# A change to a kernel

A Trainium2 kernel in raw Bass. Each change is traced through the code before it is run; then its result is given, and at the end why.

## The inputs

From the reference program:

~~~python
D_MODEL = 1024
BATCH = 1
SEQ = 512
DEPTH = 2
DEC_BATCH = 1
DEC_SEQ = 32
PAST_LEN = 256
CHUNK = 64
A_PAST_CHUNKS = 8
N_HEADS_A = 8
HEAD_DIM_A = 64
REL_MIN = -(CHUNK - 1)
REL_MAX = 2 * CHUNK
N_REL = REL_MAX - REL_MIN + 1
N_HEADS_B = 4
HEAD_K_B = 64
HEAD_V_B = 128
GATE_RANK = 16
GATE_NORM = 16.0
CONV_W = 31
D_FF = 4 * D_MODEL
N_AB_LAYERS = (DEPTH + 1) // 2
N_C_LAYERS = DEPTH // 2
EPS = 1e-6
WA = N_HEADS_A * HEAD_DIM_A
KB = N_HEADS_B * HEAD_K_B
VB = N_HEADS_B * HEAD_V_B
P_AB = 3 * WA + 2 * KB + 2 * VB + GATE_RANK
kernel_name = "chunk_band_gla_conformer_hybrid_step"
_drawn_inputs = setup_inputs
def setup_inputs(seed: int = 0) -> dict:
    key = jax.random.key(seed)
    ks = jax.random.split(key, 32)
    def nrm(k, shape, scale):
        return jax.random.normal(k, shape, jnp.float32) * scale
    la_len = min(A_PAST_CHUNKS * CHUNK, PAST_LEN)
    return {
        "x_prompt": nrm(ks[0], (BATCH, SEQ, D_MODEL), 1.0),
        "x_sample": nrm(ks[1], (DEC_BATCH, DEC_SEQ, D_MODEL), 1.0),
        "cache_a_k": nrm(ks[2], (N_AB_LAYERS, DEC_BATCH, la_len, N_HEADS_A, HEAD_DIM_A), 1.0),
        "cache_a_v": nrm(ks[3], (N_AB_LAYERS, DEC_BATCH, la_len, N_HEADS_A, HEAD_DIM_A), 1.0),
        "state_b": nrm(ks[4], (N_AB_LAYERS, DEC_BATCH, N_HEADS_B, HEAD_K_B, HEAD_V_B), 0.5),
        "cache_c": nrm(ks[5], (N_C_LAYERS, DEC_BATCH, CONV_W - 1, D_MODEL), 0.5),
        "norm_mix_g": 1.0 + nrm(ks[6], (DEPTH, D_MODEL), 0.02),
        "norm_ffn_g": 1.0 + nrm(ks[7], (DEPTH, D_MODEL), 0.02),
        "w_in_ab": nrm(ks[8], (N_AB_LAYERS, D_MODEL, P_AB), D_MODEL ** -0.5),
        "a_q_norm_g": 1.0 + nrm(ks[9], (N_AB_LAYERS, HEAD_DIM_A), 0.02),
        "a_k_norm_g": 1.0 + nrm(ks[10], (N_AB_LAYERS, HEAD_DIM_A), 0.02),
        "a_rel_bias": nrm(ks[11], (N_AB_LAYERS, N_HEADS_A, N_REL), 0.5),
        "b_gate_w_up": nrm(ks[12], (N_AB_LAYERS, GATE_RANK, KB), GATE_RANK ** -0.5),
        "b_gate_b": nrm(ks[13], (N_AB_LAYERS, KB), 0.1),
        "b_out_norm_g": 1.0 + nrm(ks[14], (N_AB_LAYERS, HEAD_V_B), 0.02),
        "w_out_ab": nrm(ks[15], (N_AB_LAYERS, D_MODEL, D_MODEL), D_MODEL ** -0.5),
        "c_w_pw1": nrm(ks[16], (N_C_LAYERS, D_MODEL, 2 * D_MODEL), D_MODEL ** -0.5),
        "c_b_pw1": nrm(ks[17], (N_C_LAYERS, 2 * D_MODEL), 0.02),
        "c_w_dw": nrm(ks[18], (N_C_LAYERS, CONV_W, D_MODEL), CONV_W ** -0.5),
        "c_b_dw": nrm(ks[19], (N_C_LAYERS, D_MODEL), 0.02),
        "c_ln_g": 1.0 + nrm(ks[20], (N_C_LAYERS, D_MODEL), 0.02),
        "c_ln_b": nrm(ks[21], (N_C_LAYERS, D_MODEL), 0.02),
        "c_w_pw2": nrm(ks[22], (N_C_LAYERS, D_MODEL, D_MODEL), D_MODEL ** -0.5),
        "c_b_pw2": nrm(ks[23], (N_C_LAYERS, D_MODEL), 0.02),
        "w_ffn_up": nrm(ks[24], (DEPTH, D_MODEL, D_FF), D_MODEL ** -0.5),
        "w_ffn_down": nrm(ks[25], (DEPTH, D_FF, D_MODEL), D_FF ** -0.5),
    }
def setup_inputs(seed=0):
    import zlib
    import numpy as np
    out = dict(_drawn_inputs(seed))
    spreads = {}
    factors = {'a_q_norm_g': 111.813,
     'b_out_norm_g': 16.531,
     'c_b_dw': 3.75,
     'c_ln_g': 141.157,
     'c_ln_b': 126.556,
     'c_b_pw2': 96.759,
     'norm_ffn_g': 5.043,
     'a_rel_bias': 4.889}
    for name, (base, spread) in spreads.items():
        noise = np.random.default_rng([zlib.crc32(name.encode()), seed]).standard_normal(out[name].shape)
        drawn = base * np.exp(spread * noise) if base else spread * noise
        out[name] = __import__('jax').numpy.asarray(drawn.astype(out[name].dtype))
    for name, factor in factors.items():
        out[name] = (out[name] * factor).astype(out[name].dtype)
    return out
~~~

## The kernel

This version passes the check below. Parts that the changes do not touch are left out, as marked.

~~~python
from contextlib import ExitStack
import concourse.bass as bass
from concourse import mybir
F32 = mybir.dt.float32
F32R = mybir.dt.float32r
ACT = mybir.ActivationFunctionType
ALU = mybir.AluOpType
AX = mybir.AxisListType
P = 128
D = 1024
KT = D // P
SEQ, DEC = 512, 32
TOK = SEQ + DEC
HALF = TOK // 2
TT = SEQ // P
NF = 4 * D // D
CHUNK = 64
HA, DA = 8, 64
HB, DKB, DVB = 4, 64, 128
PAST = 256
NREL = 192
RANK = 16
CONV = 31
PAD = CONV - 1
CW = SEQ + PAD + DEC + 2
PE_TAPS = 10
# ... lines 27 to 29 left out
U_IN, U_OUT, U_FFN0 = 0, 12, 16
U_PW1 = U_FFN0 + 8 * NF
U_PW2 = U_PW1 + 8
# ... lines 33 to 35 left out
X_MIX0, X_CAT, X_FFN0, X_MIX1, X_PW2, X_FFN1 = (8 * n for n in range(6))
V_MIX, V_FFN, V_B1, V_BDW, V_LNG, V_LNB, V_B2, V_GB, V_ON, V_QG, V_KG = 0, 16, 32, 48, 56, 64, 72, 80, 82, 83, 84
V_N = 85
T_Q, T_K, T_V, T_QB, T_KB, T_VB, T_GB = 0, 4, 8, 12, 14, 16, 20
N_PROJ = 24
def tile0(u):
    return 8 + 2 * u + (2 if u >= U_PW2 else 0)
def levels():
    return [64 >> n for n in range(7)]
def hybrid_kernel(nc, x_prompt, x_sample, cache_a_k, cache_a_v, state_b, cache_c, norm_mix_g, norm_ffn_g,
# ... lines 46 to 50 left out
    def sb(stack, name, shape, dt=F32):
        return stack.enter_context(nc.sbuf_tensor(name, shape, dt))
    def sem(name):
        return ctx.enter_context(nc.semaphore(name))
    resid = sb(ctx, "resid", [P, KT, TOK])
# ... lines 56 to 58 left out
    ident = sb(ctx, "ident", [P, P])
# ... lines 60 to 64 left out
    vec_rows = sb(ctx, "vec_rows", [V_N, P])
    vecs = sb(ctx, "vecs", [P, V_N])
    g_qk = sb(ctx, "g_qk", [P, 8])
    eps = sb(ctx, "eps", [P, 1])
    w_dw = sb(ctx, "w_dw", [P, KT, CONV])
    w_dw_h = sb(ctx, "w_dw_h", [P, KT, PE_TAPS], F32R)
    w_dw_l = sb(ctx, "w_dw_l", [P, KT, PE_TAPS])
    cc_T = sb(ctx, "cc_T", [P, KT, PAD])
# ... lines 73 to 76 left out
    sumsq = sb(ctx, "sumsq", [P, TOK])
    rstd = sb(ctx, "rstd", [P, CW])
    xn = sb(ctx, "xn", [P, 3, TOK])
    small = sb(ctx, "small", [P, 16])
# ... lines 81 to 88 stand in the diff
        x_rows = sb(over, "x_rows", [P, TT + 1, D])
        dw_rows = sb(over, "dw_rows", [CONV, D])
        cc_rows = sb(over, "cc_rows", [PAD, D])
    with ExitStack() as over:
        v_rows = sb(over, "v_rows", [P, TT + 1, HA * DA])
        vb_rows = sb(over, "vb_rows", [P, TT + 1, HB * DVB])
        with ExitStack() as att:
            k_rows = sb(att, "k_rows", [P, TT + 1, HA * DA])
            ck_T = sb(att, "ck_T", [P, 4, PAST])
        kd = sb(over, "kd", [P, 2, TOK])
        qe = sb(over, "qe", [P, 2, TOK])
        kd_rows = sb(over, "kd_rows", [P, TT + 1, HB * DKB])
    with ExitStack() as over:
        masked = sb(over, "masked", [P, 2, 8, P])
        pair = sb(over, "pair", [P, 2, P])
    with ExitStack() as over:
        sb(over, "under_x", [P, 2, KT, TOK])
        with ExitStack() as mix:
            proj = sb(mix, "proj", [P, N_PROJ, TOK])
            lr = sb(mix, "lr", [RANK, TOK])
            with ExitStack() as part:
                qk_sq = sb(part, "qk_sq", [P, 8, TOK])
                wlr = sb(part, "wlr", [P, KT, RANK])
                wlr_h = sb(part, "wlr_h", [P, KT, P], F32R)
                wlr_l = sb(part, "wlr_l", [P, KT, P], F32R)
            with ExitStack() as part:
                ck_rows = sb(part, "ck_rows", [P, 2, HA * DA])
                cv_rows = sb(part, "cv_rows", [P, 2, HA * DA])
                bias = sb(part, "bias", [P, 2, 512])
# ... lines 118 to 123 left out
            rel = sb(mix, "rel", [HA, NREL])
            rel_u = sb(mix, "rel_u", [HA, 1, 640])
        with ExitStack() as mix:
# ... lines 127 to 131 left out
            with ExitStack() as part:
                diag_h = sb(part, "diag_h", [P, 2, PE_TAPS, P], F32R)
                diag_l = sb(part, "diag_l", [P, 2, PE_TAPS, P], F32R)
# ... lines 135 to 140 stand in the diff
    rel_dram = nc.dram_tensor("rel_scratch", (HA, P, 640), F32, kind="Internal").ap()
    def slot(m):
        return ps[:, 2 * m:2 * m + 2, 0:HALF]
    def flat(m):
        return ps[:, 2 * m:2 * m + 2, :].rearrange("p a b -> p (a b)")
    def halves(ap):
        return ap.rearrange("p (a t) -> p a t", a=2)
    def sum_ps(n, w=HALF):
        return ps[:, 4 + 2 * n:6 + 2 * n, 0:w]
    def frames(c):
        return slice(c * P, c * P + (P if c < TT else DEC))
# ... lines 152 to 162 stand in the diff
    slot_free = [sem("slot_free0"), sem("slot_free1")]
    sq_ready, sumsq_step, ms_ready, std_ready, rstd_ready = (sem(n) for n in (
        "sq_ready", "sumsq_step", "ms_ready", "std_ready", "rstd_ready"))
# ... lines 166 to 172 stand in the diff
        "lr_done", "lr_ready", "gate_done", "gate_abs", "gate_min", "gate_ln", "bt_ready", "eb_ready"))
    rows_T = sem("rows_T")
    rows_out = [sem("rows_out_a"), sem("rows_out_v")]
    silu_done = sem("silu_done")
    score_done, score_read, nmax_ready, exp_done, prob_ready, probT_done, probT_ready, o_done, o_copied = (
        sem(n) for n in ("score_done", "score_read", "nmax_ready", "exp_done", "prob_ready", "probT_done",
                         "probT_ready", "o_done", "o_copied"))
    lev_diff, lev_exp, lev_ready, kd_diff, kd_exp, kd_ready, kd_T, kd_rows_ready = (sem(n) for n in (
        "lev_diff", "lev_exp", "lev_ready", "kd_diff", "kd_exp", "kd_ready", "kd_T", "kd_rows_ready"))
    pairs_done, masked_done, pair_ready, kv_done, state_ready, ob_done, ob_ready = (sem(n) for n in (
# ... lines 183 to 185 left out
        sem(n) for n in ("w_dw_hi", "w_dw_lo", "glu_hi", "glu_lo", "diag_ready", "taps_done"))
    glu_edges, conv_step, conv_ready, cvmean, cv_centred, cv_sq, cv_var, cv_std, cv_norm, cv_silu = (
        sem(n) for n in ("glu_edges", "conv_step", "conv_ready", "cvmean", "cv_centred", "cv_sq",
                         "cv_var", "cv_std", "cv_norm", "cv_silu"))
# ... lines 190 to 199 left out
    def rows_group(g):
        if g < 15:
            c, kind = g // 3, g % 3
            M = width(c)
# ... lines 204 to 220 left out
        def stream(u0, units, source, first=False):
# ... lines 222 to 228 left out
        def columns(w, at=0):
# ... lines 230 to 251 left out
    def _(pool):
        steps = [0]
        def own(ins):
            ins.then_inc(p_step, 1)
            steps[0] += 1
            pool.wait_ge(p_step, steps[0])
# ... lines 258 to 265 left out
        own(pool.affine_select(out=ident[:], in_=ident[:], compare_op=ALU.not_equal, fill=1.0, base=0,
                               pattern=[[-1, P]], channel_multiplier=1))
# ... lines 268 to 271 left out
        for n, s in enumerate(levels()):
# ... lines 273 to 275 left out
            own(pool.affine_select(out=second, in_=second, compare_op=ALU.is_ge, fill=0.0, base=0,
                                   pattern=[[-2 * s, na], [0, s]], channel_multiplier=1))
            own(pool.affine_select(out=second, in_=second, compare_op=ALU.is_ge, fill=0.0, base=s - 1,
                                   pattern=[[2 * s, na], [0, s]], channel_multiplier=-1))
        pool.affine_select(out=masks[:, 7, :], in_=masks[:, 7, :], compare_op=ALU.not_equal, fill=DKB ** -0.5,
                           base=0, pattern=[[-1, P]], channel_multiplier=1).then_inc(consts, 1)
        pool.wait_ge(rel_built, 3)
        pool.dma_start(rel_dram, rel_u[:].to_broadcast((HA, P, 640))).then_inc(rel_stored, 16)
        pool.wait_ge(rel_stored, 16)
        def sum_squares(n, k, parity, first):
            pool.wait_ge(sq_ready, k + (8 * n + 1))
            if first:
                pool.tensor_copy(sumsq[:], sq[:, parity, 0:TOK]).then_inc(sumsq_step, 1)
            else:
                pool.wait_ge(sumsq_step, k + 8 * n)
                pool.tensor_tensor(sumsq[:], sumsq[:], sq[:, parity, 0:TOK], ALU.add).then_inc(sumsq_step, 1)
        def sum_all(n):
# ... lines 293 to 295 left out
            with pool.Fori(1, KT // 4) as i:
                for q in range(4):
                    sum_squares(n, i * 4 + q, q % 2, False)
        for k in range(KT):
            sum_squares(0, k, k % 2, k == 0)
        pool.wait_ge(qk_norm, 10)
        pool.wait_ge(lr_done, 1)
        pool.dma_start(ck_rows[:], cache_a_k[0, 0].rearrange("(a p) h d -> p a (h d)", p=P)).then_inc(late_landed, 16)
        pool.dma_start(cv_rows[:], cache_a_v[0, 0].rearrange("(a p) h d -> p a (h d)", p=P)).then_inc(late_landed, 16)
        def load_bias(h):
            src = bass.AP(tensor=rel_dram.tensor, offset=h * P * 640 + P - 1, ap=[[640 - 1, P], [1, 512]])
            pool.dma_start(bias[:, h % 2, :], src).then_inc(bias_landed, 16)
            pool.wait_ge(bias_landed, 16 * (h + 1))
            pool.memset(bias[0:CHUNK, h % 2, 512 - CHUNK:512], NEG).then_inc(bias_ready, 1)
# ... lines 310 to 313 left out
        for rows, prompt, sample in ((k_rows, ak_prompt, ak_sample), (v_rows, av_prompt, av_sample)):
# ... lines 315 to 336 left out
    def _(act):
        steps = [0]
        def own(ins):
            ins.then_inc(a_step, 1)
# ... lines 341 to 349 stand in the diff
                act.dma_start(vec_rows[at:at + 1, b * DA:(b + 1) * DA], src).then_inc(rows_landed, 16)
        act.dma_start(wlr[:], w_view(w_in_ab[0])[:, :, N_PROJ * P:N_PROJ * P + RANK]).then_inc(rows_landed, 16)
        act.dma_start(dw_rows[:], c_w_dw[0]).then_inc(rows_landed, 16)
        act.dma_start(cc_rows[:], cache_c[0, 0]).then_inc(rows_landed, 16)
        act.dma_start(gate_w[:], b_gate_w_up[0]).then_inc(rows_landed, 16)
        act.dma_start(rel[:], a_rel_bias[0]).then_inc(rows_landed, 16)
        act.dma_start(state_s[:], state_b[0, 0].rearrange("(a b) k v -> (b k) a v", b=2)).then_inc(rows_landed, 16)
        def split_hi(u, i, d):
            s = d % 2
            act.wait_ge(w_landed[s], i * 16 + 16 * (u // 2 + d // 2 + 1))
# ... lines 360 to 367 stand in the diff
        def square(n, k, parity, ready, at):
            act.wait_ge(ready, at)
            if not (n == 0 and isinstance(k, int) and k < 2):
                act.wait_ge(sumsq_step, k + (8 * n - 1))
            act.activation(sq[:, parity, 0:TOK], resid_tile(k), ACT.Square).then_inc(sq_ready, 1)
# ... lines 373 to 408 stand in the diff
        act.activation(proj[:, T_GB:T_GB + 4, :], proj[:, T_GB:T_GB + 4, :], ACT.Silu).then_inc(silu_done, 1)
        for g in range(0, 17, 2):
            act.wait_ge(rows_T, g + 1)
            dst, src = rows_group(g)
            act.activation(dst, src, ACT.Copy).then_inc(rows_out[0], 1)
# ... lines 414 to 482 left out
        for k in range(KT):
            if k < 4:
# ... lines 485 to 488 left out
                src = proj[:, T_Q + k, :]
            else:
# ... lines 491 to 509 stand in the diff
            return evacuate
        def ffn(layer, u0, last):
# ... lines 512 to 518 stand in the diff
                    last(u)
        ffn(0, U_FFN0, lambda u: phase(u, 4, squares_of(2, u)))
        norm(2, X_MIX1)
        def gate(i, s):
            m = i * 2 + s
            act.wait_ge(taps_done, m + 1)
            for t in range(PE_TAPS):
                for part, w in ((diag_h, w_dw_h[:].bitcast(F32)), (diag_l, w_dw_l[:])):
                    w = w.rearrange("p k c -> p (k c)")
                    ins = act.activation(part[:, s, t, :], ident[:], ACT.Identity,
                                         scale=w[:, bass.ds(m * PE_TAPS + t, 1)])
            ins.then_inc(diag_ready, 1)
            act.wait_ge(gemm_done, i * 4 + (tile0(U_PW1 + s) + 1))
            act.activation(halves(sig[:, s, :]), slot(0), ACT.Sigmoid,
                           bias=vecs[:, bass.ds(i * 2 + (V_B1 + 8 + s), 1)]).then_inc(slot_free[0], 1)
# ... lines 534 to 548 left out
        act.activation(rstd[:].rearrange("p (a t) -> p a t", a=2), sum_ps(1, CW // 2), ACT.Sqrt,
                       bias=eps[:, 0:1]).then_inc(cv_std, 1)
        for k in range(KT):
            act.wait_ge(cv_norm, k + 1)
            if k >= 3:
                act.wait_ge(xl_ready, X_PW2 + k - 2)
            for to, of in ((slice(0, SEQ), slice(0, SEQ)), (slice(SEQ, TOK), slice(SEQ + PAD, SEQ + PAD + DEC))):
                ins = act.activation(xn[:, k % 3, to], cv[:, k, of], ACT.Silu, scale=vecs[:, V_LNG + k:V_LNG + k + 1],
                                     bias=vecs[:, V_LNB + k:V_LNB + k + 1])
# ... lines 558 to 566 stand in the diff
                    if u + 2 * i + s + 1 < U_END:
                        split_hi(u, i, s + 1)
                    for m in range(2):
# ... lines 570 to 574 left out
                        act.activation(y_rows[:, k % 2, 0:TT, :], b[:, 0:SEQ].rearrange("p (c f) -> p c f", f=P),
                                       ACT.Copy).then_inc(y_stage, 1)
                        act.activation(y_rows[0:DEC, k % 2, TT, :], b[0:DEC, 512:512 + P], ACT.Copy)\
                            .then_inc(y_stage, 1)
# ... lines 579 to 593 stand in the diff
            for c in range(TT + 1):
                if k == 0:
                    pe.wait_ge(x_landed[c], 16)
                M = width(c)
# ... lines 598 to 603 stand in the diff
            return ins
        def norm(n):
            pe.wait_ge(sumsq_step, 8 * (n + 1))
            mean_of(sum_ps(0), sumsq, mean_d).then_inc(ms_ready, 1)
        def tile(s, m, xh, xl, ready=None):
            for k in range(KT):
# ... lines 610 to 612 left out
                for q, (a, b) in enumerate(((w_h, xh), (w_h, xl), (w_l, xh))):
                    for t in range(2):
# ... lines 615 to 639 stand in the diff
        project(4, 8, x_h, x_l, before=qk_mean)
        pe.wait_ge(wlr_lo, 1)
        pe.wait_ge(qk_std, 8)
# ... lines 643 to 683 left out
        def turn(n):
            M = width(n % 5)
# ... lines 686 to 717 left out
        for n in range(2):
            pe.wait_ge(kd_ready, n + 1)
            for c in range(TT + 1):
                M = width(c)
# ... lines 722 to 726 left out
        def pairs(m):
            h, c, b = head_of(m)
            M = width(c)
# ... lines 730 to 739 left out
        def outputs(m):
            h, c, b = head_of(m)
            M = width(c)
# ... lines 743 to 761 left out
        for h in range(HB):
# ... lines 763 to 765 left out
            if h >= 2:
                pe.wait_ge(ob_std, h - 1)
# ... lines 768 to 779 stand in the diff
                    project(u, 4, hid_h[c % 2], hid_l[c % 2])
                else:
                    last(u, hid_h[c % 2], hid_l[c % 2])
        ffn(0, U_FFN0, X_FFN0, lambda u, h, l: project(u, 4, h, l))
        norm(2)
        def gated(i, d):
            s = d % 2
            pe.wait_ge(w_lo, i * 2 + (U_PW1 + d + 1))
            for m in range(2):
                pe.wait_ge(slot_free[m], i * 2 + tile0(U_PW1 + d) // 2)
                first = isinstance(i, int) and i + d + m == 0
# ... lines 791 to 823 left out
        for n in range(2):
            at = SEQ if n == 0 else SEQ + PAD + DEC
            for k in range(KT):
                ins = pe.transpose(flat(n)[0:PAD, k * P:(k + 1) * P], glu[:, k, at:at + PAD], ident[:])
            ins.then_inc(gemm_done, 1)
        add_taps(KT // 2 - 1, 1)
        add_mean(KT // 2 - 1, 0)
        add_mean(KT // 2 - 1, 1, stop=True).then_inc(cvmean, 1)
        for k in range(KT):
# ... lines 833 to 839 stand in the diff
                if k >= 2:
                    pe.wait_ge(y_stage, 2 * (k - 1))
                for c in range(TT + 1):
# ... lines 843 to 857 left out
    def _(dve):
        steps = [0]
        def own(ins):
            ins.then_inc(v_step, 1)
            steps[0] += 1
            dve.wait_ge(v_step, steps[0])
        dve.engine_nop().then_inc(hidl_done, 2)
# ... lines 865 to 906 stand in the diff
                        dve.wait_ge(xl_ready, x0 + k - 2)
                    dve.scalar_tensor_tensor(out=xn[:, k % 3, :], in0=resid[:, k, :],
                                             scalar=vecs[:, gain + k:gain + k + 1], in1=rstd[:, 0:TOK],
# ... lines 910 to 938 stand in the diff
            dst, src = rows_group(g)
            dve.tensor_copy(dst, src).then_inc(rows_out[1], 1)
        dve.wait_ge(rows_T, 15)
        for n in range(2):
# ... lines 943 to 945 left out
            dve.tensor_tensor(gl_b[:], gl_b[:], gl_a[:], ALU.subtract).then_inc(gate_ln, 1)
# ... lines 947 to 1044 left out
        for h in range(HB):
            dve.wait_ge(ob_std, h + 1)
            own(dve.reciprocal(rstd[:, 0:TOK], sumsq[:]))
            o = proj[:, T_VB + h, :]
            own(dve.scalar_tensor_tensor(out=o, in0=o, scalar=vecs[:, V_ON:V_ON + 1], in1=rstd[:, 0:TOK],
                                         op0=ALU.mult, op1=ALU.mult))
# ... lines 1051 to 1057 stand in the diff
                    dve.wait_ge(gemm_done, i * 4 + (tile0(u0 + s) + m + 1))
                    r = halves(at(resid, k))
                    if bias_at is None:
                        dve.tensor_tensor(r, slot(m), r, ALU.add).then_inc(slot_free[m], 1)
# ... lines 1062 to 1076 stand in the diff
            return evacuate
        def ffn(layer, u0, last):
# ... lines 1079 to 1091 stand in the diff
        def glu_conv(i, s):
            m = i * 2 + s
            dve.wait_ge(slot_free[0], m + (tile0(U_PW1) // 2 + 1))
            dve.wait_ge(gemm_done, i * 4 + (tile0(U_PW1 + s) + 2))
# ... lines 1096 to 1141 left out
        own(dve.reciprocal(rstd[:], rstd[:]))
        for k in range(KT + 1):
            if k < KT:
# ... lines 1145 to 1153 stand in the diff
                    if u + 2 * i + s + 1 < U_END:
                        split_lo(u, i, s + 1)
                    for m in range(2):
                        k = 4 * i + 2 * s + m
                        dve.wait_ge(gemm_done, tile0(u + 2 * i + s) + m + 1)
# ... lines 1159 to 1193 left out
~~~

## The check

Each version is built for the chip and then run in the instruction-level simulator with its race detector on. The run must end, and the outputs must be finite and agree with the reference within bounds. A version can fail by a data race, a semaphore race, a deadlock, NaN or inf, wrong values, a read of memory that it has not written, or a refusal by the build. The simulator fills memory that was never written with NaN and refuses most reads of bytes that still belong to an earlier tile. The race detector takes semaphore waits and drains, with what follows from them, as order. Queue order serves between TensorE's matmuls and transposes, except in the row-tile case below; on another engine it does not order a compute instruction's write after an earlier compute instruction's read, whatever the distance. It also counts as data races, when nothing orders them, two engines on one PSUM bank and 32-partition quadrant, reads included; two matmuls from different row tiles of one tiling mode into one bank and quadrant; and two Pool instructions in which different Q7 cores both read or both write the same 16 partitions, the cores being counted from each operand's start partition. A wait on an engine's compute instruction covers its earlier compute instructions. Most reads of SBUF or PSUM bytes last written under another tensor's name are refused, padding included.

## Change 1, to the kernel above

~~~diff
--- before.py
+++ after.py
@@ -81,8 +81,11 @@
     with ExitStack() as over:
         x_h = sb(over, "x_h", [P, KT, TOK], F32R)
         x_l = sb(over, "x_l", [P, KT, TOK], F32R)
-        hid_h = [sb(over, f"hid_h{n}", [P, KT, TOK], F32R) for n in range(2)]
-        hid_l = [sb(over, f"hid_l{n}", [P, KT, TOK], F32R) for n in range(2)]
+        xf_h = sb(over, "xf_h", [P, KT, TOK], F32R)
+        odd_h = sb(over, "odd_h", [P, KT, TOK], F32R)
+        xf_l = sb(over, "xf_l", [P, KT, TOK], F32R)
+        odd_l = sb(over, "odd_l", [P, KT, TOK], F32R)
+        hid_h, hid_l = (x_h, odd_h), (x_l, odd_l)
         relu = sb(over, "relu", [P, 2, TOK])
         relu2 = sb(over, "relu2", [P, 2, TOK])
     with ExitStack() as over:
@@ -135,6 +138,7 @@
             ccn = sb(mix, "ccn", [PAD, 2, D])
         y_rows = sb(over, "y_rows", [P, 2, TT + 1, P])
         y_fin = sb(over, "y_fin", [P, 2, TOK])
+    r_tok = xn[:, 0, :]
     bt = proj[:, T_V:T_V + 2, :]
     eb = proj[:, T_V + 2:T_V + 4, :]
     ps = ctx.enter_context(nc.psum_tensor("ps", [P, 8, 512], F32))
@@ -152,11 +156,13 @@
     def width(c):
         return P if c < TT else DEC
     x_landed = [sem(f"x_landed{c}") for c in range(TT + 1)]
-    rows_landed = sem("rows_landed")
+    gains_landed, rows_landed = sem("gains_landed"), sem("rows_landed")
     late_landed = sem("late_landed")
     w_landed = [sem("w_landed0"), sem("w_landed1")]
     w_hi, w_lo = sem("w_hi"), sem("w_lo")
     consts = sem("consts")
+    gains_T, gains_ready = sem("gains_T"), sem("gains_ready")
+    r_ready = sem("r_ready")
     vec_T = sem("vec_T")
     vec_ready = sem("vec_ready")
     gemm_done = sem("gemm_done")
@@ -166,7 +172,7 @@
     xn_ready, xh_ready, xl_ready = sem("xn_ready"), sem("xh_ready"), sem("xl_ready")
     relu2_done, hidh_done, hidl_done = sem("relu2_done"), sem("hidh_done"), sem("hidl_done")
     wlr_hi, wlr_lo = sem("wlr_hi"), sem("wlr_lo")
-    qk_sq_a, qk_sq_v, qk_ms, qk_std, qk_norm = (sem(n) for n in ("qk_sq_a", "qk_sq_v", "qk_ms", "qk_std", "qk_norm"))
+    qk_sq_ready, qk_ms, qk_std, qk_norm = (sem(n) for n in ("qk_sq_ready", "qk_ms", "qk_std", "qk_norm"))
     rel_built, rel_stored, bias_landed, bias_ready = (sem(n) for n in (
         "rel_built", "rel_stored", "bias_landed", "bias_ready"))
     lr_done, lr_ready, gate_done, gate_abs, gate_min, gate_ln, bt_ready, eb_ready = (sem(n) for n in (
@@ -341,9 +347,11 @@
             steps[0] += 1
             act.wait_ge(a_step, steps[0])
         rows = lambda v: v.rearrange("a (r p) -> (a r) p", p=P)
-        for at, n, src in ((V_MIX, 16, rows(norm_mix_g)), (V_FFN, 16, rows(norm_ffn_g)), (V_B1, 16, rows(c_b_pw1)),
-                           (V_BDW, 8, rows(c_b_dw)), (V_LNG, 8, rows(c_ln_g)), (V_LNB, 8, rows(c_ln_b)),
-                           (V_B2, 8, rows(c_b_pw2)), (V_GB, 2, rows(b_gate_b)), (V_ON, 1, b_out_norm_g)):
+        for at, n, src in ((V_MIX, 16, rows(norm_mix_g)), (V_FFN, 16, rows(norm_ffn_g))):
+            act.dma_start(vec_rows[at:at + n, :], src).then_inc(gains_landed, 16)
+        for at, n, src in ((V_B1, 16, rows(c_b_pw1)), (V_BDW, 8, rows(c_b_dw)), (V_LNG, 8, rows(c_ln_g)),
+                           (V_LNB, 8, rows(c_ln_b)), (V_B2, 8, rows(c_b_pw2)), (V_GB, 2, rows(b_gate_b)),
+                           (V_ON, 1, b_out_norm_g)):
             act.dma_start(vec_rows[at:at + n, :], src).then_inc(rows_landed, 16)
         for at, src in ((V_QG, a_q_norm_g), (V_KG, a_k_norm_g)):
             for b in range(2):
@@ -360,8 +368,14 @@
             if not (u == 0 and isinstance(i, int) and i == 0 and d < 2):
                 act.wait_ge(gemm_done, i * 2 * 2 + (tile0(u + d - 2) + 2))
             act.activation(w_h[:, s], w_raw[:, s], ACT.Copy).then_inc(w_hi, 1)
-        def phase(u0, units, evacuate, last=False):
-            with act.Fori(0, units // 2) as i:
+        def phase(u0, units, evacuate, first=None):
+            if first:
+                for s in range(2):
+                    split_hi(u0, 0, s + 1)
+                    if s == 0:
+                        first()
+                    evacuate(0, s)
+            with act.Fori(1 if first else 0, units // 2) as i:
                 for s in range(2):
                     split_hi(u0, i, s + 1)
                     evacuate(i, s)
@@ -373,36 +387,41 @@
         def resid_tile(k):
             return resid[:, k, :] if isinstance(k, int) else \
                 resid[:, bass.ds(k, 1), :].rearrange("p o t -> p (o t)")
-        act.wait_ge(rows_landed, 16 * 19)
+        def hi_gain(x0, xh, k, gain, ready, at):
+            act.wait_ge(ready, at)
+            act.activation(xh[:, k, :] if isinstance(k, int) else
+                           xh[:, bass.ds(k, 1), :].rearrange("p o t -> p (o t)"), resid_tile(k), ACT.Copy,
+                           scale=vecs[:, bass.ds(k + gain, 1)]).then_inc(xh_ready, 1)
+        def frame_std(n):
+            act.wait_ge(ms_ready, n + 1)
+            act.activation(halves(sumsq[:]), sum_ps(0), ACT.Sqrt, bias=eps[:, 0:1]).then_inc(std_ready, 1)
         act.wait_ge(consts, 1)
-        act.activation(wlr_h[:, :, 0:RANK], wlr[:], ACT.Copy).then_inc(wlr_hi, 1)
+        act.wait_ge(gains_ready, 1)
         for k in range(KT):
+            hi_gain(0, x_h, k, V_MIX, slot_free[k % 2], k // 2 + 1)
+            if k == 1:
+                split_hi(0, 0, 0)
             square(0, k, k % 2, slot_free[k % 2], k // 2 + 1)
-        split_hi(0, 0, 0)
         act.wait_ge(vec_ready, 1)
         act.activation(w_dw_h[:], w_dw[:, :, 0:PE_TAPS], ACT.Copy).then_inc(w_dw_hi, 1)
+        act.activation(wlr_h[:, :, 0:RANK], wlr[:], ACT.Copy).then_inc(wlr_hi, 1)
         def norm(n, x0):
-            act.wait_ge(ms_ready, n + 1)
-            act.activation(halves(sumsq[:]), sum_ps(0), ACT.Sqrt, bias=eps[:, 0:1]).then_inc(std_ready, 1)
+            frame_std(n)
             for k in range(KT):
-                act.wait_ge(xn_ready, 8 * n + k + 1)
+                act.wait_ge(xn_ready, k + 1)
                 act.activation(x_h[:, k, :], xn[:, k % 3, :], ACT.Copy).then_inc(xh_ready, 1)
-        norm(0, X_MIX0)
-        def proj_tile(t):
-            return proj[:, bass.ds(t, 1), :].rearrange("p o (a t) -> p (o a) t", a=2)
-        def evac_qk(i, s):
-            act.wait_ge(gemm_done, i * 4 + (tile0(s) + 1))
-            act.activation(proj_tile(i * 4 + 2 * s), slot(0), ACT.Copy)
-            act.activation(qk_sq[:, bass.ds(i * 4 + 2 * s, 1), :].rearrange("p o (a t) -> p (o a) t", a=2),
-                           slot(0), ACT.Square).then_inc(slot_free[0], 1)
-        def evac_rest(i, s):
-            act.wait_ge(gemm_done, i * 4 + (tile0(4 + s) + 1))
-            act.activation(proj_tile(i * 4 + (8 + 2 * s)), slot(0), ACT.Copy).then_inc(slot_free[0], 1)
+        def squares_qk(i, s):
+            for m in range(2):
+                t = i * 4 + (2 * s + m)
+                act.wait_ge(slot_free[m], i * 2 + (tile0(s) // 2 + 1))
+                act.activation(qk_sq[:, bass.ds(t, 1), :], proj[:, bass.ds(t, 1), :], ACT.Square)\
+                    .then_inc(qk_sq_ready, 1)
+        def std_qk(i, s):
             act.wait_ge(qk_ms, i * 2 + (s + 1))
             act.wait_ge(qk_norm, i * 2 + (s + 2))
             act.activation(halves(sumsq[:]), sum_ps(s), ACT.Sqrt, bias=eps[:, 0:1]).then_inc(qk_std, 1)
-        phase(0, 4, evac_qk)
-        phase(4, 8, evac_rest)
+        phase(0, 4, squares_qk, first=lambda: frame_std(0))
+        phase(4, 8, std_qk)
         act.wait_ge(lr_done, 1)
         act.activation(halves(lr[:]), ps[0:RANK, 4:6, 0:HALF], ACT.Copy).then_inc(lr_ready, 1)
         act.wait_ge(slot_free[1], tile0(U_OUT) // 2)
@@ -491,19 +510,21 @@
                 act.wait_ge(ob_cat, k - 3)
                 src = proj[:, T_VB + k - 4, :]
             act.activation(x_h[:, k, :], src, ACT.Copy).then_inc(xh_ready, 1)
-        def squares_of(n, u0):
+        def squares_of(n, u0, gain=None):
             def evacuate(i, s):
                 for m in range(2):
-                    square(n, i * 4 + (2 * s + m), m, slot_free[m], i * 2 + (tile0(u0 + s) // 2 + 1))
+                    k, at = i * 4 + (2 * s + m), i * 2 + (tile0(u0 + s) // 2 + 1)
+                    if gain is not None:
+                        hi_gain(n, xf_h, k, gain, slot_free[m], at)
+                    square(n, k, m, slot_free[m], at)
             return evacuate
-        phase(U_OUT, 4, squares_of(1, U_OUT))
-        norm(1, X_FFN0)
+        phase(U_OUT, 4, squares_of(1, U_OUT, V_FFN))
         def hidden(layer, c, u0):
             base = 4 * 8 * layer + 8 * c
             def evacuate(i, s):
                 for m in range(2):
-                    act.wait_ge(gemm_done, i * 4 + (tile0(u0 + s) + m + 1))
-                    act.activation(halves(relu[:, m, :]), slot(m), ACT.Relu).then_inc(slot_free[m], 1)
+                    act.wait_ge(slot_free[m], i * 2 + (tile0(u0 + s) // 2 + 1))
+                    act.activation(relu2[:, m, :], relu[:, m, :], ACT.Square).then_inc(relu2_done, 1)
                     act.wait_ge(relu2_done, i * 4 + (base + 2 * s + m + 1))
                     act.activation(hid_h[c % 2][:, bass.ds(i * 4 + (2 * s + m), 1), :].rearrange("p o t -> p (o t)"),
                                    relu2[:, m, :], ACT.Copy).then_inc(hidh_done, 1)
@@ -512,7 +533,7 @@
             for n, (way, c) in enumerate(FFN_ORDER):
                 u = u0 + 4 * n
                 if way == "up":
-                    phase(u, 4, hidden(layer, c, u))
+                    phase(u, 4, hidden(layer, c, u), first=(lambda: frame_std(2 * layer + 1)) if c == 0 else None)
                 elif c < NF - 1:
                     phase(u, 4, lambda i, s: None)
                 else:
@@ -558,9 +579,8 @@
             ins.then_inc(cv_silu, 1)
             act.wait_ge(cv_silu, k + 1)
             act.activation(x_h[:, k, :], xn[:, k % 3, :], ACT.Copy).then_inc(xh_ready, 1)
-        phase(U_PW2, 4, squares_of(3, U_PW2))
-        norm(3, X_FFN1)
         act.wait_ge(stored, 16 * 8)
+        phase(U_PW2, 4, squares_of(3, U_PW2, V_FFN + 8))
         def y_out(u):
             for i in range(2):
                 for s in range(2):
@@ -579,15 +599,9 @@
         ffn(1, U_FFN1, y_out)
     @block.tensor
     def _(pe):
-        pe.wait_ge(rows_landed, 16 * 19)
+        pe.wait_ge(gains_landed, 32)
         pe.wait_ge(consts, 1)
-        pe.transpose(ps[:, 4, 0:V_N], vec_rows[:], ident[0:V_N, 0:V_N]).then_inc(vec_T, 1)
-        for k in range(KT):
-            ins = pe.transpose(ps[:, 5, k * CONV:(k + 1) * CONV], dw_rows[:, k * P:(k + 1) * P], ident[0:CONV, 0:CONV])
-        ins.then_inc(vec_T, 1)
-        for k in range(KT):
-            ins = pe.transpose(ps[:, 6, k * PAD:(k + 1) * PAD], cc_rows[:, k * P:(k + 1) * P], ident[0:PAD, 0:PAD])
-        ins.then_inc(vec_T, 1)
+        pe.transpose(ps[:, 4, 0:V_B1], vec_rows[0:V_B1, :], ident[0:V_B1, 0:V_B1]).then_inc(gains_T, 1)
         for k in range(KT):
             if k >= 2:
                 pe.wait_ge(slot_free[k % 2], k // 2)
@@ -598,6 +612,14 @@
                 ins = pe.transpose(flat(k % 2)[:, c * P:c * P + M], x_rows[0:M, c, k * P:(k + 1) * P],
                                    ident[0:M, 0:M])
             ins.then_inc(gemm_done, 1)
+        pe.wait_ge(rows_landed, 16 * 17)
+        pe.transpose(ps[:, 7, 0:V_N], vec_rows[:], ident[0:V_N, 0:V_N]).then_inc(vec_T, 1)
+        for k in range(KT):
+            ins = pe.transpose(ps[:, 5, k * CONV:(k + 1) * CONV], dw_rows[:, k * P:(k + 1) * P], ident[0:CONV, 0:CONV])
+        ins.then_inc(vec_T, 1)
+        for k in range(KT):
+            ins = pe.transpose(ps[:, 6, k * PAD:(k + 1) * PAD], cc_rows[:, k * P:(k + 1) * P], ident[0:PAD, 0:PAD])
+        ins.then_inc(vec_T, 1)
         def mean_of(dst, src, w, n=HALF, start=True, stop=True):
             for a in range(2):
                 ins = pe.matmul(dst[:, a, :], w[:], src[:, a * n:(a + 1) * n], start=start, stop=stop)
@@ -615,25 +637,30 @@
                         ins = pe.matmul(ps[:, 2 * m + t, 0:HALF], a[:, s, k, w], b[:, k, t * HALF:(t + 1) * HALF],
                                         start=(k == 0 and q == 0), stop=(k == KT - 1 and q == 2))
             ins.then_inc(gemm_done, 1)
-        def unit(u0, i, s, xh, xl, ready=None):
+        def unit(u0, i, s, xh, xl, ready=None, between=None):
             pe.wait_ge(w_lo, i * 2 + (u0 + s + 1))
             for m in range(2):
                 pe.wait_ge(slot_free[m], i * 2 + tile0(u0 + s) // 2)
                 tile(s, m, xh, xl, ready if s == 0 and m == 0 else None)
-        def project(u0, units, xh, xl, x0=None, before=lambda i, s: None, after=lambda i, s: None):
+                if between and m == 0:
+                    between()
+        def project(u0, units, xh, xl, x0=None, before=lambda i, s: None, after=lambda i, s: None, between=None):
             ready = None if x0 is None else (lambda k: pe.wait_ge(xl_ready, x0 + k + 1))
-            with pe.Fori(0, units // 2) as i:
+            if between:
+                unit(u0, 0, 0, xh, xl, ready, between)
+                unit(u0, 0, 1, xh, xl)
+                ready = None
+            with pe.Fori(1 if between else 0, units // 2) as i:
                 for s in range(2):
                     before(i, s)
                     unit(u0, i, s, xh, xl, ready)
                     after(i, s)
-        norm(0)
-        project(0, 4, x_h, x_l, X_MIX0)
+        def mean_square():
+            pe.wait_ge(vec_ready, 1)
+            norm(0)
+        project(0, 4, x_h, x_l, X_MIX0, between=mean_square)
         def qk_mean(i, s):
-            if s == 0:
-                pe.wait_ge(slot_free[0], tile0(4) // 2)
-            else:
-                pe.wait_ge(qk_sq_v, 4)
+            pe.wait_ge(qk_sq_ready, 8)
             pe.wait_ge(qk_norm, i * 2 + (s + 1))
             src = qk_sq[:, bass.ds(i * 2 + s, 1), :].rearrange("p o t -> p (o t)")
             mean_of(sum_ps(s), src, mean_ha).then_inc(qk_ms, 1)
@@ -768,12 +795,14 @@
             mean_of(sum_ps(h % 2), sq[:, h % 2, :], mean_hb).then_inc(ob_ms, 1)
         pe.wait_ge(ob_std, HB)
         project(U_OUT, 4, x_h, x_l, X_CAT)
-        norm(1)
         def ffn(layer, u0, x0, last):
             for n, (way, c) in enumerate(FFN_ORDER):
                 u = u0 + 4 * n
                 if way == "up":
-                    project(u, 4, x_h, x_l, x0 if c == 0 else None)
+                    if c == 0:
+                        project(u, 4, xf_h, xf_l, x0, between=lambda: norm(2 * layer + 1))
+                    else:
+                        project(u, 4, xf_h, xf_l)
                     continue
                 pe.wait_ge(hidl_done, 2 + 32 * layer + 8 * (c + 1))
                 if c < NF - 1:
@@ -833,7 +862,6 @@
             pe.wait_ge(cv_sq, k + 1)
             mean_of(sum_ps(1, CW // 2), sq[:, k % 2, :], mean_d, CW // 2, k == 0, k == KT - 1).then_inc(cv_var, 1)
         project(U_PW2, 4, x_h, x_l, X_PW2)
-        norm(3)
         def last_down(u, h, l):
             def rows_of(k):
                 pe.wait_ge(y_ready, k + 1)
@@ -865,42 +893,39 @@
         dve.engine_nop().then_inc(qk_norm, 2)
         dve.engine_nop().then_inc(conv_ready, 1)
         dve.engine_nop().then_inc(taps_done, 2)
-        dve.wait_ge(rows_landed, 16 * 19)
-        near = 384 + NREL - 1
-        dve.tensor_copy(rel_u[:, 0, 0:383], rel[:, NREL - 1:NREL].to_broadcast((HA, 383))).then_inc(rel_built, 1)
-        dve.tensor_copy(rel_u[:, 0, 383:near], rel[:, ::-1]).then_inc(rel_built, 1)
-        dve.tensor_copy(rel_u[:, 0, near:640], rel[:, 0:1].to_broadcast((HA, 640 - near))).then_inc(rel_built, 1)
-        dve.wait_ge(vec_T, 1)
-        own(dve.tensor_copy(vecs[:], ps[:, 4, 0:V_N]))
-        for k in range(4):
-            dve.tensor_scalar(g_qk[:, k:k + 1], vecs[:, V_QG:V_QG + 1], DA ** -0.5, None, ALU.mult)
-            dve.tensor_copy(g_qk[:, 4 + k:5 + k], vecs[:, V_KG:V_KG + 1])
-        dve.wait_ge(vec_T, 2)
-        dve.tensor_copy(w_dw[:].rearrange("p k c -> p (k c)"), ps[:, 5, 0:KT * CONV])
-        dve.wait_ge(vec_T, 3)
-        dve.tensor_copy(cc_T[:].rearrange("p k c -> p (k c)"), ps[:, 6, 0:KT * PAD]).then_inc(vec_ready, 1)
-        dve.wait_ge(wlr_hi, 1)
-        dve.tensor_tensor(wlr_l[:, :, 0:RANK], wlr[:], wlr_h[:, :, 0:RANK].bitcast(F32), ALU.subtract)\
-            .then_inc(wlr_lo, 1)
-        for k in range(KT):
-            dve.wait_ge(gemm_done, k + 1)
-            dve.tensor_copy(resid[:, k, :], flat(k % 2)[:, 0:TOK]).then_inc(slot_free[k % 2], 1)
+        dve.wait_ge(gains_T, 1)
+        dve.tensor_copy(vecs[:, 0:V_B1], ps[:, 4, 0:V_B1]).then_inc(gains_ready, 1)
+        dve.wait_ge(gains_ready, 1)
         def split_lo(u, i, d):
             s = d % 2
             dve.wait_ge(w_hi, i * 2 + (u + d + 1))
             dve.tensor_tensor(w_l[:, s], w_raw[:, s], w_h[:, s].bitcast(F32), ALU.subtract).then_inc(w_lo, 1)
-        def phase(u0, units, evacuate):
-            with dve.Fori(0, units // 2) as i:
+        def phase(u0, units, evacuate, first=None):
+            if first:
+                for s in range(2):
+                    split_lo(u0, 0, s + 1)
+                    if s == 0:
+                        first()
+                    evacuate(0, s)
+            with dve.Fori(1 if first else 0, units // 2) as i:
                 for s in range(2):
                     split_lo(u0, i, s + 1)
                     evacuate(i, s)
+        def lo_gain(k, x0, xl, xh, gain):
+            dve.wait_ge(xh_ready, k + (x0 + 1))
+            r, l, h = at(resid, k), at(xl, k), at(xh, k).bitcast(F32)
+            dve.scalar_tensor_tensor(out=l, in0=r, scalar=vecs[:, bass.ds(k + gain, 1)], in1=h,
+                                     op0=ALU.mult, op1=ALU.subtract).then_inc(xl_ready, 1)
+        def frame_scale(n):
+            dve.wait_ge(std_ready, n + 1)
+            dve.reciprocal(r_tok, sumsq[:]).then_inc(r_ready, 1)
+            dve.wait_ge(r_ready, (n + 3) // 2)
         def lo(k, x0, src):
             dve.wait_ge(xh_ready, x0 + k + 1)
             dve.tensor_tensor(x_l[:, k, :], src, x_h[:, k, :].bitcast(F32), ALU.subtract).then_inc(xl_ready, 1)
         def norm(n, x0, gain):
             dve.wait_ge(std_ready, n + 1)
-            dve.reciprocal(rstd[:, 0:TOK], sumsq[:]).then_inc(rstd_ready, 1)
-            dve.wait_ge(rstd_ready, n + 1 + (8 if n else 0))
+            own(dve.reciprocal(rstd[:, 0:TOK], sumsq[:]))
             for k in range(KT + 1):
                 if k < KT:
                     if k >= 3:
@@ -910,29 +935,50 @@
                                              op0=ALU.mult, op1=ALU.mult).then_inc(xn_ready, 1)
                 if k >= 1:
                     lo(k - 1, x0, xn[:, (k - 1) % 3, :])
-        split_lo(0, 0, 0)
+        def at(tensor, t):
+            return tensor[:, t, :] if isinstance(t, int) else tensor[:, bass.ds(t, 1), :].rearrange("p o t -> p (o t)")
+        for k in range(KT + 1):
+            if k < KT:
+                dve.wait_ge(gemm_done, k + 1)
+                dve.tensor_copy(resid[:, k, :], flat(k % 2)[:, 0:TOK]).then_inc(slot_free[k % 2], 1)
+            if k == 2:
+                split_lo(0, 0, 0)
+            if k:
+                dve.wait_ge(slot_free[(k - 1) % 2], (k + 1) // 2)
+                lo_gain(k - 1, X_MIX0, x_l, x_h, V_MIX)
+        dve.wait_ge(vec_T, 1)
+        own(dve.tensor_copy(vecs[:, V_B1:V_N], ps[:, 7, V_B1:V_N]))
+        for k in range(4):
+            dve.tensor_scalar(g_qk[:, k:k + 1], vecs[:, V_QG:V_QG + 1], DA ** -0.5, None, ALU.mult)
+            dve.tensor_copy(g_qk[:, 4 + k:5 + k], vecs[:, V_KG:V_KG + 1])
+        dve.wait_ge(vec_T, 2)
+        dve.tensor_copy(w_dw[:].rearrange("p k c -> p (k c)"), ps[:, 5, 0:KT * CONV])
+        dve.wait_ge(vec_T, 3)
+        dve.tensor_copy(cc_T[:].rearrange("p k c -> p (k c)"), ps[:, 6, 0:KT * PAD]).then_inc(vec_ready, 1)
+        near = 384 + NREL - 1
+        dve.tensor_copy(rel_u[:, 0, 0:383], rel[:, NREL - 1:NREL].to_broadcast((HA, 383))).then_inc(rel_built, 1)
+        dve.tensor_copy(rel_u[:, 0, 383:near], rel[:, ::-1]).then_inc(rel_built, 1)
+        dve.tensor_copy(rel_u[:, 0, near:640], rel[:, 0:1].to_broadcast((HA, 640 - near))).then_inc(rel_built, 1)
         dve.wait_ge(w_dw_hi, 1)
         dve.tensor_tensor(w_dw_l[:], w_dw[:, :, 0:PE_TAPS], w_dw_h[:].bitcast(F32), ALU.subtract)\
             .then_inc(w_dw_lo, 1)
-        norm(0, X_MIX0, V_MIX)
-        def at(tensor, t):
-            return tensor[:, bass.ds(t, 1), :].rearrange("p o t -> p (o t)")
-        def evac_qk(i, s):
-            dve.wait_ge(gemm_done, i * 4 + (tile0(s) + 2))
-            t = i * 4 + (2 * s + 1)
-            dve.tensor_copy(halves(at(proj, t)), slot(1)).then_inc(slot_free[1], 1)
-            dve.wait_ge(slot_free[1], i * 2 + (tile0(s) // 2 + 1))
-            dve.tensor_tensor(at(qk_sq, t), at(proj, t), at(proj, t), ALU.mult).then_inc(qk_sq_v, 1)
+        dve.wait_ge(wlr_hi, 1)
+        dve.tensor_tensor(wlr_l[:, :, 0:RANK], wlr[:], wlr_h[:, :, 0:RANK].bitcast(F32), ALU.subtract)\
+            .then_inc(wlr_lo, 1)
+        def scaled(i, s, u0):
+            for m in range(2):
+                dve.wait_ge(gemm_done, i * 4 + (tile0(u0 + s) + m + 1))
+                dve.tensor_tensor(halves(at(proj, i * 4 + (2 * (u0 + s) + m))), slot(m), halves(r_tok), ALU.mult)\
+                    .then_inc(slot_free[m], 1)
         def evac_rest(i, s):
-            dve.wait_ge(gemm_done, i * 4 + (tile0(4 + s) + 2))
-            dve.tensor_copy(halves(at(proj, i * 4 + (8 + 2 * s + 1))), slot(1)).then_inc(slot_free[1], 1)
+            scaled(i, s, 4)
             t = i * 2 + s
             dve.wait_ge(qk_std, t + 1)
             dve.reciprocal(rstd[:, 0:TOK], sumsq[:]).then_inc(rstd_ready, 1)
-            dve.wait_ge(rstd_ready, t + 2)
+            dve.wait_ge(rstd_ready, t + 1)
             dve.scalar_tensor_tensor(out=at(proj, t), in0=at(proj, t), scalar=g_qk[:, bass.ds(t, 1)],
                                      in1=rstd[:, 0:TOK], op0=ALU.mult, op1=ALU.mult).then_inc(qk_norm, 1)
-        phase(0, 4, evac_qk)
+        phase(0, 4, lambda i, s: scaled(i, s, 0), first=lambda: frame_scale(0))
         phase(4, 8, evac_rest)
         for g in range(1, 17, 2):
             dve.wait_ge(rows_T, g + 1)
@@ -1051,7 +1097,7 @@
             dve.tensor_tensor(o, o, proj[:, T_GB + h, :], ALU.mult).then_inc(ob_cat, 1)
         for k in range(KT):
             lo(k, X_CAT, proj[:, T_Q + k if k < 4 else T_VB + k - 4, :])
-        def add_resid(u0, bias_at=None):
+        def add_resid(u0, bias_at=None, x0=None, gain=None):
             def evacuate(i, s):
                 for m in range(2):
                     k = i * 4 + (2 * s + m)
@@ -1062,15 +1108,19 @@
                     else:
                         dve.scalar_tensor_tensor(out=r, in0=slot(m), scalar=vecs[:, bass.ds(k + bias_at, 1)], in1=r,
                                                  op0=ALU.add, op1=ALU.add).then_inc(slot_free[m], 1)
+                if gain is not None:
+                    for m in range(2):
+                        lo_gain(i * 4 + (2 * s + m), x0, xf_l, xf_h, gain)
             return evacuate
         def hidden(layer, c, u0):
             base = 32 * layer + 8 * c
             def evacuate(i, s):
                 for m in range(2):
                     t = i * 4 + (2 * s + m)
-                    dve.wait_ge(slot_free[m], i * 2 + (tile0(u0 + s) // 2 + 1))
+                    dve.wait_ge(gemm_done, i * 4 + (tile0(u0 + s) + m + 1))
                     dve.wait_ge(hidl_done, t + base + 1)
-                    dve.tensor_tensor(relu2[:, m, :], relu[:, m, :], relu[:, m, :], ALU.mult).then_inc(relu2_done, 1)
+                    dve.scalar_tensor_tensor(out=halves(relu[:, m, :]), in0=slot(m), scalar=0.0, in1=halves(r_tok),
+                                             op0=ALU.max, op1=ALU.mult).then_inc(slot_free[m], 1)
                     dve.wait_ge(hidh_done, t + (base + 1))
                     dve.tensor_tensor(at(hid_l[c % 2], t), relu2[:, m, :], at(hid_h[c % 2], t).bitcast(F32),
                                       ALU.subtract).then_inc(hidl_done, 1)
@@ -1079,13 +1129,12 @@
             for n, (way, c) in enumerate(FFN_ORDER):
                 u = u0 + 4 * n
                 if way == "up":
-                    phase(u, 4, hidden(layer, c, u))
+                    phase(u, 4, hidden(layer, c, u), first=(lambda: frame_scale(2 * layer + 1)) if c == 0 else None)
                 elif c < NF - 1:
                     phase(u, 4, add_resid(u))
                 else:
                     last(u)
-        phase(U_OUT, 4, add_resid(U_OUT))
-        norm(1, X_FFN0, V_FFN)
+        phase(U_OUT, 4, add_resid(U_OUT, None, X_FFN0, V_FFN))
         ffn(0, U_FFN0, lambda u: phase(u, 4, add_resid(u)))
         norm(2, X_MIX1, V_MIX + 8)
         dve.wait_ge(glu_edges, 3)
@@ -1145,9 +1194,8 @@
                 dve.tensor_tensor(cv[:, k, :], cv[:, k, :], rstd[:], ALU.mult).then_inc(cv_norm, 1)
             if k >= 1:
                 lo(k - 1, X_PW2, xn[:, (k - 1) % 3, :])
-        phase(U_PW2, 4, add_resid(U_PW2, V_B2))
-        norm(3, X_FFN1, V_FFN + 8)
         dve.wait_ge(stored, 16 * 8)
+        phase(U_PW2, 4, add_resid(U_PW2, V_B2, X_FFN1, V_FFN + 8))
         def y_out(u):
             for i in range(2):
                 for s in range(2):
~~~

### Trace

**Step 1. The diff, hunk by hunk.**
- Allocation: `xf_h`, `odd_h`, `xf_l`, `odd_l` replace the four hidden buffers. `hid_h`, `hid_l` become `(x_h, odd_h)` and `(x_l, odd_l)`. `r_tok` is `xn[:, 0, :]`.
- Semaphores: `gains_landed`, `gains_T`, `gains_ready`, `r_ready` and `qk_sq_ready` are new. `rows_landed` now counts 17 DMAs.
- ACT: gains load first, and `hi_gain` writes `x_h` or `xf_h` from `resid`. `phase` gains `first`, the squares read `proj`, and `hidden` squares `relu`.
- PE: the gain transpose goes to bank 4. The `vec_rows` transpose moves to bank 7, after the x transposes, with dw (5) and cc (6). `between` places the mean after the first tile.
- DVE: the `rel_u` copies move below the resid loop. `lo_gain` and `frame_scale` are new, and `scaled` multiplies by `r_tok`. `hidden` computes max and multiply from PSUM.
- The norms 0, 1 and 3 become gain-first. The `stored` wait moves above `U_PW2` on ACT and DVE.
- No hunk touches the Pool block.

**Step 2. DMA counts.** The early loop issues two DMAs onto `gains_landed`, giving 32, and PE waits for 32. The rest are 7 vector rows, 4 q/k gain rows and wlr, dw, cc, gate, rel, state. That is 17, and PE waits for `16 * 17`. ACT's read of `wlr` follows `vec_ready`, and DVE's read of `rel` follows `vec_T`. Both come after PE's wait, so the removed direct waits are covered.

**Step 3. Gain transpose.** `vec_rows[0:32]` with a 32x32 identity gives [128, 32] in bank 4. DVE copies it to `vecs[:, 0:32]` and increments `gains_ready`, and ACT waits for 1. The columns used are V_MIX 0..15 and V_FFN 16..31, all inside 0..31. Mean 0 reuses banks 4 and 5 only after `vec_ready`, which follows every DVE read of banks 4 to 7.

**Step 4. Does anything live under the early `x_h` write?** The first `over` stack opens with `x_h` and `x_l`, each 8*544*4 = 17408 bytes per partition. It then closes, and the next `with ExitStack() as over:` opens with `x_rows` [P, 5, 1024], 20480 bytes. A closed tensor's space is released, so `x_rows` begins where `x_h` begins. The filler `under_x` [P, 2, KT, TOK] in the later stack, which holds `proj` above the pair, shows that these stacks share one base. Therefore `x_h` is bytes 0..17407 and `x_rows` is bytes 0..20479 of the same region.

**Step 5. Running the first trips against that overlap.**
- PE at k=0 waits for all `x_landed`, reads `x_rows[.., c, 0:128]` and increments `gemm_done` to 1.
- DVE copies `resid[:, 0]` and sets `slot_free[0]` to 1.
- ACT runs `hi_gain(0, x_h, 0, V_MIX, slot_free[0], 1)`, which writes `x_h[:, 0, :]`, bytes 0..2175.
- PE at k=1 has no slot wait. It reads `x_rows[.., 0, 128:256]`, bytes 512..1023, for its c=0 transpose.

Is the write ordered after that read? ACT holds `gains_ready` and `slot_free[0] >= 1`. The latter follows `gemm_done >= 1`, which covers only k=0. Nothing on ACT waits for PE's k=1 work. So the write and the read share bytes 512..1023 without order.

**Step 6. Later trips of the same overlap.** PE at k=2 waits for `slot_free[0] >= 1`, the same value that releases `hi_gain` 0, and reads bytes 1024..1535. At k=3 it reads bytes 1536..2047, still inside the `x_h[:, 0]` write. PE has no wait on `xh_ready` in this loop, so no order exists in the other direction either. If ACT is done by then, PE would read gained values. Before the change, `x_h` was written only in `norm(0)`, after `sumsq_step` 8 and hence after all the transposes.

**Step 7. Does the start-up end at all?** Pool's program order is `pool.wait_ge(rel_built, 3)`, the DMA, `rel_stored`, and only then `sum_squares(0, k, ...)`. DVE now increments `rel_built` after its KT+1 loop. That loop at k=4 calls `lo_gain(3)`, which waits for `xh_ready >= 4`. ACT's fourth `hi_gain` comes after `square(0, 2, ...)`, which waits for `sumsq_step >= 2 - 1 = 1`. That increment needs Pool past `rel_built`. The cycle is Pool, DVE, ACT, Pool. The values freeze at `xh_ready` 3, `sumsq_step` 0 and `rel_built` 0. PE stops too: k=7 needs `slot_free[1] >= 3`, which is at 2. The version therefore hangs as well, but only from ACT's k=2 square onward.

**Step 8. `r_tok`.** `frame_scale` waits for `(n + 3) // 2`, giving 1, 2, 3 for n = 0, 1, 3, which match the three increments. `xn` is otherwise used only by `norm(2)` and the convolution. The uses of r 0 and r 1 end before `norm(2)`. DVE's `lo` waits on `xh_ready`, which covers ACT's last `xn` reads before r 3.

**Step 9. Algebra.** A per-token scale commutes with the projection. `max(slot, 0) * r` with r positive equals the relu of the scaled input, and its square follows. The instruction has one PSUM tensor input, `slot(m)`, and one in SBUF, which is legal for VectorE.

**Step 10. q/k squares.** Four units of two tiles give `qk_sq_ready` 8, and PE waits for 8. `rstd_ready` now starts at 0, so the wait `t + 1` fits. DVE's `norm(2)` uses `own`, and ACT's wait `xn_ready >= k + 1` fits because it is the only norm incrementing it.

**Step 11. Hidden buffers.** The first up chunk reads `xf_h` and writes `x_h`, and `xf_h` stays intact for later up chunks. The six large buffers keep the old total, so space does not grow.

**Step 12. Weighing.** Two faults stand. The hang of step 7 is certain, but it needs three trips of ACT's loop. The overlap of step 5 is met at ACT's first `hi_gain`, against PE's k=1 and later transposes, with no order under any schedule. The forecast is a data race on the bytes shared by `x_h` and `x_rows`, with the deadlock behind it.

Verdict before the run: it fails with a data race (chance of passing: 2 in 100).

### Result

The version failed with a data race.

~~~text
RaceCondition: Single-core race (core 0)
WRITE(x_h) without proper synchronization with prior op READ(x_rows) which is PE instruction #7, but this WRITE is only synchronized with PE instructions through #6.
Prior Instruction I-3005 :  PE Matmult out=[dt.float32@ps_set+1024:[[4096, 128], [1, 128]]] in=[dt.float32@ident_set:[[128, 128], [1, 128]], dt.float32@x_rows_set+128:[[5120, 128], [1, 128]]] start_tensor_calc=True stop_tensor_calc=True is_transpose=True tile_size=(128, 128) tile_position=(0, 0) 
Current Instruction I-937 : ACT Activation wait:S[slot_free0]>=1 out=[dt.float32r@x_h_set:[[4352, 128], [1, 544]]] in=[dt.float32@resid_set:[[4352, 128], [1, 544]], 0, dt.float32@vecs_set:[[85, 128], [1, 1]], 0] func=ActivationFunctionType.Copy  update:S[xh_ready]++1
~~~

## Trying a fix

Step 5 found it: ACT's `x_h` write holds `slot_free0` >= 1, PE through #6, while #7 reads `x_rows` at +128. The rows need space off the early pair. Step 7's `rel_built` cycle and the unscaled `lr` are mended too.

~~~diff
--- before.py
+++ after.py
@@ -90,4 +90,5 @@
         relu2 = sb(over, "relu2", [P, 2, TOK])
     with ExitStack() as over:
+        sb(over, "under_rows", [P, 2, KT, TOK])
         x_rows = sb(over, "x_rows", [P, TT + 1, D])
         dw_rows = sb(over, "dw_rows", [CONV, D])
@@ -350,4 +351,5 @@
         for at, n, src in ((V_MIX, 16, rows(norm_mix_g)), (V_FFN, 16, rows(norm_ffn_g))):
             act.dma_start(vec_rows[at:at + n, :], src).then_inc(gains_landed, 16)
+        act.dma_start(rel[:], a_rel_bias[0]).then_inc(gains_landed, 16)
         for at, n, src in ((V_B1, 16, rows(c_b_pw1)), (V_BDW, 8, rows(c_b_dw)), (V_LNG, 8, rows(c_ln_g)),
                            (V_LNB, 8, rows(c_ln_b)), (V_B2, 8, rows(c_b_pw2)), (V_GB, 2, rows(b_gate_b)),
@@ -361,5 +363,4 @@
         act.dma_start(cc_rows[:], cache_c[0, 0]).then_inc(rows_landed, 16)
         act.dma_start(gate_w[:], b_gate_w_up[0]).then_inc(rows_landed, 16)
-        act.dma_start(rel[:], a_rel_bias[0]).then_inc(rows_landed, 16)
         act.dma_start(state_s[:], state_b[0, 0].rearrange("(a b) k v -> (b k) a v", b=2)).then_inc(rows_landed, 16)
         def split_hi(u, i, d):
@@ -424,5 +425,4 @@
         phase(4, 8, std_qk)
         act.wait_ge(lr_done, 1)
-        act.activation(halves(lr[:]), ps[0:RANK, 4:6, 0:HALF], ACT.Copy).then_inc(lr_ready, 1)
         act.wait_ge(slot_free[1], tile0(U_OUT) // 2)
         act.activation(proj[:, T_GB:T_GB + 4, :], proj[:, T_GB:T_GB + 4, :], ACT.Silu).then_inc(silu_done, 1)
@@ -600,5 +600,5 @@
     @block.tensor
     def _(pe):
-        pe.wait_ge(gains_landed, 32)
+        pe.wait_ge(gains_landed, 48)
         pe.wait_ge(consts, 1)
         pe.transpose(ps[:, 4, 0:V_B1], vec_rows[0:V_B1, :], ident[0:V_B1, 0:V_B1]).then_inc(gains_T, 1)
@@ -613,5 +613,5 @@
                                    ident[0:M, 0:M])
             ins.then_inc(gemm_done, 1)
-        pe.wait_ge(rows_landed, 16 * 17)
+        pe.wait_ge(rows_landed, 16 * 16)
         pe.transpose(ps[:, 7, 0:V_N], vec_rows[:], ident[0:V_N, 0:V_N]).then_inc(vec_T, 1)
         for k in range(KT):
@@ -897,4 +897,8 @@
         dve.tensor_copy(vecs[:, 0:V_B1], ps[:, 4, 0:V_B1]).then_inc(gains_ready, 1)
         dve.wait_ge(gains_ready, 1)
+        near = 384 + NREL - 1
+        dve.tensor_copy(rel_u[:, 0, 0:383], rel[:, NREL - 1:NREL].to_broadcast((HA, 383))).then_inc(rel_built, 1)
+        dve.tensor_copy(rel_u[:, 0, 383:near], rel[:, ::-1]).then_inc(rel_built, 1)
+        dve.tensor_copy(rel_u[:, 0, near:640], rel[:, 0:1].to_broadcast((HA, 640 - near))).then_inc(rel_built, 1)
         def split_lo(u, i, d):
             s = d % 2
@@ -956,8 +960,4 @@
         dve.wait_ge(vec_T, 3)
         dve.tensor_copy(cc_T[:].rearrange("p k c -> p (k c)"), ps[:, 6, 0:KT * PAD]).then_inc(vec_ready, 1)
-        near = 384 + NREL - 1
-        dve.tensor_copy(rel_u[:, 0, 0:383], rel[:, NREL - 1:NREL].to_broadcast((HA, 383))).then_inc(rel_built, 1)
-        dve.tensor_copy(rel_u[:, 0, 383:near], rel[:, ::-1]).then_inc(rel_built, 1)
-        dve.tensor_copy(rel_u[:, 0, near:640], rel[:, 0:1].to_broadcast((HA, 640 - near))).then_inc(rel_built, 1)
         dve.wait_ge(w_dw_hi, 1)
         dve.tensor_tensor(w_dw_l[:], w_dw[:, :, 0:PE_TAPS], w_dw_h[:].bitcast(F32), ALU.subtract)\
@@ -981,4 +981,7 @@
         phase(0, 4, lambda i, s: scaled(i, s, 0), first=lambda: frame_scale(0))
         phase(4, 8, evac_rest)
+        dve.wait_ge(lr_done, 1)
+        dve.tensor_tensor(halves(lr[:]), ps[0:RANK, 4:6, 0:HALF], halves(xn[0:RANK, 0, :]), ALU.mult)\
+            .then_inc(lr_ready, 1)
         for g in range(1, 17, 2):
             dve.wait_ge(rows_T, g + 1)
~~~

The rows move to bytes 34816..63487, under `proj`, first written after `gemm_done` 9, past all row transposes; no total grows. `rel` joins the gains (3 and 16 DMAs), so `rel_built` precedes the resid loop and frees Pool. `lr` came from `x_h` without the token factor; DVE now multiplies it by `r_tok`. The risks are left-out waits that counted on ACT's `lr` copy, and the earlier `stored` wait, whose issuers are not printed. Chance of passing: 71 in 100.

The patched version passed the check.

The pass confirms the patched version in the simulator; it was not run on a chip. The move of the rows cures the race, and the early `rel_built` breaks step 7's cycle, though no run showed that hang. It gives up a little of the early start: the gain transpose also waits for `rel`, and three copies precede the first `resid` copy. No run shows the `lr` edit was needed; "`lr` came from `x_h`" guesses at left-out lines.

## Why change 1 failed

The deciding rule comes from the code and the message: tensors of `over` stacks opened one after the other can share bytes, so a write to one has to be ordered after the earlier tensor's last read of the bytes that it overwrites. Before the change, `norm(0)` met it by waiting behind `sumsq_step` 8 and `ms_ready`.

A chip is exposed too: the Trainium skill's architecture overview says engines run in parallel and synchronise only through semaphores, so ACT can overwrite input columns before PE reads them.

The trace in hindsight. Step 5 decided it, with the right base, bytes and semaphore value.

Step 6 is false in "`x_h` was written only in `norm(0)`": the later norms and the concatenation copy `act.activation(x_h[:, k, :], src, ACT.Copy)` wrote it too. `norm(0)` was merely the first. Its "no order exists in the other direction either" holds for k=1 to 3, but not from k=4 on: PE there waits for `slot_free[0] >= 2`, which DVE posts with its copy of `resid` 2, after `lo_gain(0)` has waited for `xh_ready >= 1`. The k=4, c=0 read of bytes 2048 to 2559 thus always follows ACT's first write, which ends at 2175, and finds overwritten bytes. Step 12's "k=1 and later transposes, with no order under any schedule" errs in the same way.

Step 7's deadlock recounts correctly: `xh_ready` 3, `sumsq_step` 0, `rel_built` 0, `slot_free[1]` 2. No run reached it. The patched version posts `rel_built` before DVE's `resid` loop and leaves Pool's order alone. `rel_stored` therefore still precedes Pool's sums, and through `ms_ready` ACT's `qk_sq` writes, whose bytes `rel_u` likely shares.

Step 9 passes over `lr`. In the failing version ACT copies it from PSUM with no printed factor, while `x_h` no longer carries the token factor. Its matmul stands in left-out lines, so the slip is likely, not shown. `x_prompt` and `x_sample` are drawn at scale 1 over 1024 columns, so the factor is near 1, and the check may not tell the two forms apart.

The layout above `lr` and the other uses of `xn` rest partly on left-out lines.

To carry over. When a change writes a buffer earlier, list the tensors of other closed stacks that share its bytes, and check that the writer's wait covers their last read of the bytes written, not just the first. When a block of increments moves later on one engine, check what stands behind the waits for them on the others. When a scale moves behind a product, list every product that reads the unscaled operand.
